# A change to a kernel

A Trainium2 kernel in raw Bass. Each change is traced through the code before it is run; then its result is given, and at the end why.

## The inputs

From the reference program:

~~~python
D_MODEL = 1024
BATCH = 1
SEQ = 1024
DEPTH = 1
MLA_HEADS = 8
QK_NOPE_DIM = 128
QK_ROPE_DIM = 64
V_HEAD_DIM = 128
Q_LORA_RANK = 384
KV_LORA_RANK = 256
MLA_WIDTH = MLA_HEADS * V_HEAD_DIM
QK_HEAD_DIM = QK_NOPE_DIM + QK_ROPE_DIM
ROPE_THETA = 10000.0
ATTN_BLOCK = 128
SSM_HEAD_DIM = 64
SSM_HEADS = 16
SSM_WIDTH = SSM_HEADS * SSM_HEAD_DIM
SSM_GROUPS = 2
SSM_STATE = 128
CONV_WIDTH = 4
CHUNK = 128
CONV_CH = SSM_WIDTH + 2 * SSM_GROUPS * SSM_STATE
MIX_WIDTH = MLA_WIDTH + SSM_WIDTH
IN_SPLITS = (Q_LORA_RANK, KV_LORA_RANK + QK_ROPE_DIM, MLA_WIDTH, CONV_CH, SSM_HEADS, SSM_WIDTH)
IN_WIDTH = sum(IN_SPLITS)
DEEPNORM_ALPHA = (2.0 * DEPTH) ** 0.25
DEEPNORM_BETA = (8.0 * DEPTH) ** -0.25
RMS_EPS = 1e-6
LN_EPS = 1e-5
kernel_name = "hybrid_mla_ssd_parallel_heads_deepnorm_adaln"
_drawn_inputs = setup_inputs
def setup_inputs(seed: int = 0) -> dict:
    key = jax.random.key(seed)
    ks = jax.random.split(key, 20)
    f32 = jnp.float32
    n = lambda k, shape, s: jax.random.normal(k, shape, f32) * s
    L = DEPTH
    dt0 = jnp.exp(jax.random.uniform(ks[12], (L, SSM_HEADS), f32, math.log(1e-3), math.log(1e-1)))
    return {
        "x": jax.random.normal(ks[0], (BATCH, SEQ, D_MODEL), f32),
        "c": jax.random.normal(ks[1], (BATCH, D_MODEL), f32),
        "positions": jnp.broadcast_to(jnp.arange(SEQ, dtype=jnp.int32), (BATCH, SEQ)),
        "w_ada": n(ks[2], (L, D_MODEL, 3 * D_MODEL), 0.5 * D_MODEL ** -0.5),
        "b_ada": n(ks[3], (L, 3 * D_MODEL), 0.02),
        "w_in": n(ks[4], (L, D_MODEL, IN_WIDTH), D_MODEL ** -0.5),
        "q_norm_g": 1.0 + n(ks[5], (L, Q_LORA_RANK), 0.05),
        "w_qb": n(ks[6], (L, Q_LORA_RANK, MLA_HEADS * QK_HEAD_DIM), Q_LORA_RANK ** -0.5),
        "kv_norm_g": 1.0 + n(ks[7], (L, KV_LORA_RANK), 0.05),
        "w_kvb": n(ks[8], (L, KV_LORA_RANK, MLA_HEADS * (QK_NOPE_DIM + V_HEAD_DIM)), KV_LORA_RANK ** -0.5),
        "conv_w": n(ks[9], (L, CONV_WIDTH, CONV_CH), CONV_WIDTH ** -0.5),
        "conv_b": n(ks[10], (L, CONV_CH), 0.02),
        "dt_bias": dt0 + jnp.log(-jnp.expm1(-dt0)),
        "a_log": jnp.log(jax.random.uniform(ks[13], (L, SSM_HEADS), f32, 1.0, 16.0)),
        "d_skip": 1.0 + n(ks[14], (L, SSM_HEADS), 0.1),
        "ssm_norm_g": 1.0 + n(ks[15], (L, SSM_WIDTH), 0.05),
        "w_out": n(ks[16], (L, MIX_WIDTH, D_MODEL), DEEPNORM_BETA * MIX_WIDTH ** -0.5),
        "ln_g": 1.0 + n(ks[17], (L, D_MODEL), 0.05),
        "ln_b": n(ks[18], (L, D_MODEL), 0.02),
    }
def setup_inputs(seed=0):
    import zlib
    import numpy as np
    out = dict(_drawn_inputs(seed))
    spreads = {}
    factors = {'b_ada': 5.685,
     'q_norm_g': 8.0,
     'w_qb': 4.023,
     'kv_norm_g': 8.0,
     'conv_b': 8.0,
     'd_skip': 5.303,
     'ssm_norm_g': 6.446,
     'ln_b': 2.909}
    for name, (base, spread) in spreads.items():
        noise = np.random.default_rng([zlib.crc32(name.encode()), seed]).standard_normal(out[name].shape)
        drawn = base * np.exp(spread * noise) if base else spread * noise
        out[name] = __import__('jax').numpy.asarray(drawn.astype(out[name].dtype))
    for name, factor in factors.items():
        out[name] = (out[name] * factor).astype(out[name].dtype)
    return out
~~~

## The kernel

This version passes the check below. Parts that the changes do not touch are left out, as marked.

~~~python
from contextlib import ExitStack
import numpy as np
import concourse.bass as bass
from concourse import mybir
F32 = mybir.dt.float32
F32R = mybir.dt.float32r
I32 = mybir.dt.int32
ALU = mybir.AluOpType
ACT = mybir.ActivationFunctionType
AX = mybir.AxisListType
P = 128
D = 1024
S = 1024
KT = D // P
HB = 512
NHALF = S // HB
HEADS = 8
ROPE = 64
QW = 192
QLT = 3
KLT = 2
LAT = QLT + KLT
SSM_H = 16
NST = 8
CONVT = 12
TAPS = 4
CHUNKS = S // P
W_KV_ROPE = 640
W_ZATT = 704
W_XBC = 1728
W_DT = 3264
W_ZSSM = 3280
Z_ATT0 = 5
Z_SSM0 = 13
C_CONVW, C_CONVB, C_QG, C_KVG, C_SG, NVEC = 24, 72, 84, 87, 89, 97
ALPHA = 2.0 ** 0.25
RMS_EPS = 1e-6
LN_EPS = 1e-5
SCALE = 192.0 ** -0.5
NEG = -1.0e30
MAGIC = 12582912.0
# ... lines 42 to 44 left out
RT = 4
RING = 4
TURNED = (0, 1, 2, 3, 4, 6, 8, 10)
DT0, AC0 = 64, 96
B0 = 64
R_HI, R_LO, R_SEL, NROPEC = 4, 5, 6, 14
def build_layer(nc, x, c, pos, w_ada, b_ada, w_in, qg, w_qb, kvg, w_kvb, conv_w, conv_b, dt_bias,
                a_log, d_skip, ssmg, w_out, ln_g, ln_b, ropec, out):
    scr = nc.dram_tensor("proj_scratch", [21, P, S], F32).ap()
    scy = nc.dram_tensor("ssm_scratch", [NST, P, S], F32).ap()
    scg = nc.dram_tensor("ssm_gated_scratch", [NST, P, S], F32).ap()
    sco = nc.dram_tensor("attn_scratch", [HEADS, P, S], F32).ap()
    ctx = ExitStack()
    with ctx:
        def at(offset, spec):
            made = []
            for name, shape, dt in spec:
                made.append(nc.alloc_sbuf_tensor_at(name, shape, dt, offset=offset))
                offset += -(-int(np.prod(shape[1:])) * 4 // 32) * 32
            return made, offset
        def sem(name):
            return ctx.enter_context(nc.semaphore(name))
# ... lines 67 to 102 left out
            (f"vl{i}", [P, CHUNKS, P], F32R)])[0] for i in range(2)]
        (rl, pth, ptl, prob, zs, ob), ta_at = at(reg_b + 56 * 1024, [
            ("rl", [P, 2, S], F32), ("pth", [P, CHUNKS, HB], F32R), ("ptl", [P, CHUNKS, HB], F32R),
            ("prob", [P, 2, S], F32), ("zs", [P, S], F32), ("ob", [P, S], F32)])
        (ta, tb, sqa, vt), e = at(ta_at, [("ta", [P, S], F32), ("tb", [P, S], F32), ("sqa", [P, 2, S], F32), ("vt", [P, S], F32)])
        assert e <= top
        MX, OW = HB * 4, D * 4
        slot_at = [reg_a + q * 2 * (MX + OW) for q in range(3)] + [reg_b]
        raw_at = [reg_b + 2 * (MX + OW), reg_b + 3 * (MX + OW), reg_a + 40 * 1024, reg_a + 40 * 1024 + MX + OW]
        mxh, mxl, owh, owl = zip(*[at(o, [(f"mxh{q}", [P, HB], F32R), (f"mxl{q}", [P, HB], F32R), (f"owh{q}", [P, D], F32R),
                                          (f"owl{q}", [P, D], F32R)])[0] for q, o in enumerate(slot_at)])
        mxr, owr = zip(*[at(o, [(f"mxr{q}", [P, HB], F32), (f"owr{q}", [P, D], F32)])[0] for q, o in enumerate(raw_at)])
        (rs,), _ = at(ta_at, [("rs", [P, 2, S], F32)])
        (res, lgb, lbb, yn, bns), e = at(reg_b + 28 * 1024, [
            ("res", [P, CHUNKS, D], F32), ("lgb", [P, D], F32), ("lbb", [P, D], F32), ("yn", [P, RT, D], F32),
            ("bns", [P, CHUNKS, 24], F32)])
        assert e <= ta_at
        bank = [ctx.enter_context(nc.psum_tensor(f"bank{i}", [P, 2, HB], F32)) for i in range(4)]
        def bk(i):
            return bank[i // 2][:, i % 2, :]
        FIRST = (2, 3, 0, 1, 4, 5, 6, 7, 8, 9)
        def unit_at(u, h):
            return FIRST.index(u) if isinstance(h, int) and h == 0 else u
        def unit_bank(u, h):
            if isinstance(h, int) and h == 0:
                return bk(4 + FIRST.index(u) % 4)
            return bk(6) if u in (1, 3) else bk(7)
        HW_PART = (slice(0, 768), slice(768, 1280))
        c_in = sem("c_in")
        vec_in = sem("vec_in")
        small_in = sem("small_in")
        x_in = [sem(f"x_in{k}") for k in range(KT)]
        ada_in = [sem(f"ada_in{q}") for q in range(4)]
        colv_mm = sem("colv_mm")
        colv_ready = sem("colv_ready")
        gate_in = sem("gate_in")
        gate_acc = sem("gate_acc")
        gate_mm = sem("gate_mm")
        gate_ready = sem("gate_ready")
        consts = sem("consts")
        eps_ready = sem("eps_ready")
        ada_acc = sem("ada_acc")
        xt_ready = sem("xt_ready")
        uf_ready = sem("uf_ready")
        u_split = sem("u_split")
        u_split_last = sem("u_split_last")
        mod_mm = sem("mod_mm")
        w_in_sem = [sem("w_raw_in0"), sem("w_raw_in1")]
        w_hi = sem("w_hi")
        w_split = sem("w_split")
        proj_ready = sem("proj_ready")
        proj_evac = sem("proj_evac")
        dt_v = sem("dt_v")
# ... lines 156 to 202 left out
        hp_hi = sem("hp_hi")
        hp_evac = sem("hp_evac")
        qr_swapped = sem("qr_swapped")
        qr_sum = sem("qr_sum")
# ... lines 207 to 215 left out
        pv_ready = sem("pv_ready")
        o_ready = sem("o_ready")
        o_out = sem("o_out")
        z_in = sem("z_in")
# ... lines 220 to 249 left out
            def __init__(self, eng, s):
                self.eng, self.s, self.n, self.base = eng, s, 0, 0
            def link(self, ins):
                ins.then_inc(self.s, 1)
                self.n += 1
                self.eng.wait_ge(self.s, self.base + self.n)
            def loop(self, i, per):
                self.start, self.per = self.n, per
                self.base, self.n = self.start + per * i, 0
            def end(self, count):
                assert self.n == self.per, (self.n, self.per)
                self.base, self.n = 0, self.start + self.per * count
        def shift_right(pool, s):
            pool.wait_ge(gain_ready, s + 1)
            pool.tensor_tensor(yn[:, s % RT, HB:D], yn[:, s % RT, HB:D], lbb[:, HB:D], ALU.add).then_inc(y_final_pool, 1)
        def dt_columns(w):
            return w[:, 0, :, ROPE:P].rearrange("p k (r h) -> p k r h", h=16)
        def u_low(eng, k):
            eng.wait_ge(uf_ready, k + 1)
            return eng.tensor_tensor(ul[:, k, :], uf[:, k % 2, :], uh[:, k, :].bitcast(F32), ALU.subtract)
        def rope_sum(eng, h):
            eng.wait_ge(qr_swapped, 32 * h + 32)
            eng.tensor_tensor(ta[:], ta[:], tb[:], ALU.add).then_inc(qr_sum, 1)
        def rope_low(eng, b, h):
            qr = hd[b][4]
            eng.wait_ge(qr_hi, h + 1)
            eng.tensor_tensor(qr[64:128, :], ta[64:128, :], qr[64:128, :].bitcast(F32),
                              ALU.subtract).then_inc(qr_ready, 1)
        w3 = w_in[0].rearrange("(k p) n -> p k n", p=P)
        @block.sync
        def _(sp):
            sp.dma_start(ccol[:], c[0].rearrange("(p t) -> p t", t=KT)).then_inc(c_in, 16)
            def vectors():
                for dst, src in (
                    (vrow[0:24], b_ada[0].rearrange("(t p) -> t p", p=P)),
                    (vrow[24:72], conv_w[0].rearrange("k (j p) -> (k j) p", p=P)),
                    (vrow[72:84], conv_b[0].rearrange("(t p) -> t p", p=P)),
                    (vrow[84:87], qg[0].rearrange("(t p) -> t p", p=P)),
                    (vrow[87:89], kvg[0].rearrange("(t p) -> t p", p=P)),
                    (vrow[89:97], ssmg[0].rearrange("(t p) -> t p", p=P)),
                ):
                    sp.dma_start(dst, src).then_inc(vec_in, 16)
            def small_inputs():
                for dst, src in (
                    (gate_b[:], b_ada[0, 2 * D:3 * D].partition_broadcast(P)),
                    (dsr[:], d_skip[0].partition_broadcast(P)),
                    (rcst[:], ropec),
                    *[(dst[o:o + 16], src[0].rearrange("(h a) -> h a", a=1))
                      for dst, src in ((dtb, dt_bias), (alg, a_log)) for o in range(DT0, P, 16)],
                ):
                    sp.dma_start(dst, src).then_inc(small_in, 16)
# ... lines 301 to 316 left out
            def address(v):
                return v if isinstance(v, int) else sp.snap(v)
            def load_tile(p, col, wait):
                src = w3[:, :, bass.ds(address(col), P)]
                if wait is not None:
                    sp.wait_ge(w_split, wait)
                sp.dma_start(wraw[:, p], src).then_inc(w_in_sem[p], 16)
            def store_z(tile, p, i):
                dst = scr[bass.ds(address(i), 1)]
                sp.wait_ge(proj_evac, tile)
                sp.dma_start(dst, ost[:, p, :]).then_inc(z_out[p], 16)
            def store_y(i):
                col = address(i * P)
                sp.wait_ge(y_evac, 4 * i + 4)
                sp.dma_start(scy[:, :, bass.ds(col, P)].rearrange("j p l -> p j l"), xd[:]).then_inc(y_out, 16)
# ... lines 332 to 372 left out
            def latent(t):
                sp.wait_ge(w_split, 33 + t if t < 2 else 34)
                if t >= 2:
                    sp.wait_ge(lat_split, t - 1)
                sp.dma_start(wraw[:, t % 2], scr[t].rearrange("p (k n) -> p k n", n=P)).then_inc(lat_in[t % 2], 16)
# ... lines 378 to 393 left out
            def swap_q(h):
                sp.wait_ge(hp_evac, 2 if isinstance(h, int) and h == 0 else 10 * h + 4)
                sp.dma_start(tb[0:64], ta[64:128]).then_inc(qr_swapped, 16)
                sp.dma_start(tb[64:128], ta[0:64]).then_inc(qr_swapped, 16)
            swap_q(0)
            def mixed_and_weights(n):
                q, half, kt = n % RING, n // 16, n % 16
                if n >= RING:
                    sp.wait_ge(e_split, 2 * (n - RING) + 2)
                sp.dma_start(owr[q][:], w_out[0, kt * P:(kt + 1) * P, :]).then_inc(ow_in[q], 16)
                if kt == HEADS - 1:
                    sp.wait_ge(o_out, 16 * HEADS)
                src = sco[kt] if kt < HEADS else scg[kt - HEADS]
                sp.dma_start(mxr[q][:], src[:, half * HB:(half + 1) * HB]).then_inc(mx_in[q], 16)
            def head_io(h, fill):
                if fill and not (isinstance(h, int) and h == HEADS - 2):
                    head_weights(h + 2, h + 2)
                z_att, z_ssm, head = address(h + Z_ATT0), address(h + Z_SSM0), address(h)
                if not isinstance(h, int) or h > 0:
                    sp.wait_ge(o_ready, 2 * h)
                sp.dma_start(zs[:], scr[bass.ds(z_att, 1)]).then_inc(z_in, 16)
                if not fill:
# ... lines 416 to 427 left out
                sp.dma_start(scg[bass.ds(head, 1)], rl[:, 1, :]).then_inc(yg_out, 16)
                sp.wait_ge(o_ready, 2 * h + 2)
                sp.dma_start(sco[bass.ds(head, 1)], ob[:]).then_inc(o_out, 16)
            def store_rows(s):
                sp.wait_ge(y_final, s + 1)
                sp.wait_ge(y_final_pool, s + 1)
                sp.dma_start(out[0, s * P:(s + 1) * P, :], yn[:, s % RT, :]).then_inc(done[s % RT], 16)
# ... lines 435 to 454 left out
        def _(pool):
# ... lines 456 to 466 left out
            def split_tile(p, tile, cols=P):
                pool.wait_ge(w_hi, tile + 1)
                pool.tensor_tensor(wl[:, p, :, 0:cols], wraw[:, p, :, 0:cols], wh[:, p, :, 0:cols].bitcast(F32),
                                   ALU.subtract).then_inc(w_split, 1)
# ... lines 471 to 493 left out
            def weights_low(h, part):
                r = HW_PART[part]
                pool.wait_ge(hw_hi, 2 * h + part + 1)
                pool.tensor_tensor(hwl[:, r], hwr[:, r], hwh[:, r].bitcast(F32), ALU.subtract).then_inc(hw_split, 1)
            for t in range(LAT):
                if t == 2:
                    weights_low(0, 0)
                    weights_low(0, 1)
                hi, lo = (v[:, t, :] if t < QLT else w[:, t - QLT, :] for v, w in ((qlh, ckh), (qll, ckl)))
                pool.wait_ge(lat_hi, t + 1)
                pool.tensor_tensor(lo, wraw[:, t % 2].rearrange("p k n -> p (k n)"), hi.bitcast(F32),
                                   ALU.subtract).then_inc(lat_split, 1)
            def ssm_tile(h, g):
                pool.wait_ge(y_in, 16 * h + 16)
                pool.wait_ge(zy_in, 16 * h + 16)
                pool.tensor_tensor(rl[:, 1, :], rl[:, 1, :], rl[:, 0, :], ALU.mult).then_inc(yg_ready, 1)
                pool.wait_ge(yg_ready, h + 1)
                ch.link(pool.tensor_tensor(rl[:, 0, :], rl[:, 1, :], rl[:, 1, :], ALU.mult))
                pool.tensor_tensor(sqa[:, g, :], sqa[:, g, :], rl[:, 0, :], ALU.add).then_inc(sqa_ready, 1)
            def rope_query(b, h):
                rope_sum(pool, h)
                rope_low(pool, b, h)
                pool.wait_ge(qr_ready, h + 1)
            def fold_gate(n):
                pool.wait_ge(ow_in[n % RING], 16 * (n // RING + 1))
                pool.tensor_tensor(owr[n % RING][:], owr[n % RING][:], gate_b[:], ALU.mult).then_inc(ow_gated, 1)
            def beside_head(h, b):
                weights_low(h + 1, 1)
                ssm_tile(h, 0 if not isinstance(h, int) else h // 4)
                rope_query(1 - b, h + 1)
                if not (isinstance(h, int) and h == HEADS - 2):
                    weights_low(h + 2, 0)
            weights_low(1, 0)
# ... lines 527 to 548 left out
        def _(pe):
            def three(dst, ah, al, bh, bl, start, stop):
                pe.matmul(dst, ah, bh, start=start, stop=False)
                pe.matmul(dst, ah, bl, start=False, stop=False)
                return pe.matmul(dst, al, bh, start=False, stop=stop)
            pe.wait_ge(consts, 4)
            def modulation(k):
                pe.wait_ge(ada_acc, k + 1)
                for part in range(2):
                    mm = pe.matmul(bk(6)[:, 2 * k + part:2 * k + part + 1], acc[:, k % 2, part * P:(part + 1) * P],
                                   ones[:, 0:1], start=True, stop=True)
                mm.then_inc(mod_mm, 1)
            def x_transposes(k):
                pe.wait_ge(x_in[k], 16)
                if k >= 1:
                    pe.wait_ge(uf_ready, k)
                for s in range(CHUNKS):
                    m = pe.transpose(bk(4 + s // 4)[:, (s % 4) * P:(s % 4 + 1) * P],
                                     xin[:, s, k * P:(k + 1) * P], ident[:])
                m.then_inc(xt_ready, 1)
            def proj_mm(p, n, k, start, stop, cols=P):
                r = slice(n * HB, (n + 1) * HB)
                return three(bk(2 * p + n)[0:cols], wh[:, p, k, 0:cols], wl[:, p, k, 0:cols],
                             uh[:, k, r], ul[:, k, r], start, stop)
            x_transposes(0)
# ... lines 574 to 576 left out
            for k in range(KT):
# ... lines 578 to 582 left out
                if k < KT - 2:
                    pe.wait_ge(u_split, k + 1)
                else:
                    pe.wait_ge(u_split_last, k - (KT - 3))
                for p in range(2):
# ... lines 588 to 591 left out
            def proj_tile(p, tile):
                pe.wait_ge(w_split, tile + 1)
                for n in range(NHALF):
                    pe.wait_ge(proj_evac, 2 * tile + n - 3)
                    for k in range(KT):
                        mm = proj_mm(p, n, k, k == 0, k == KT - 1)
                    mm.then_inc(proj_ready, 1)
# ... lines 599 to 617 left out
            def proj_part(p, n, part, tile):
# ... lines 619 to 623 left out
                for k, q in steps:
                    a = wl if q == 2 else wh
                    b = ul if q == 1 else uh
                    mm = pe.matmul(bk(2 * p + n), a[:, p, k, :], b[:, k, n * HB:(n + 1) * HB],
                                   start=(k == 0 and q == 0), stop=(k == KT - 1 and q == 2))
                if part == 2:
                    mm.then_inc(proj_ready, 1)
            def acum_rows(r, c):
                if r == 0:
                    pe.wait_ge(bd_ready, c + 1)
                    pe.wait_ge(xdt_ready, c + 1)
                if r >= 2:
                    pe.wait_ge(arg_ready, 4 * c + r - 1)
                for i in range(2):
                    j = 2 * r + i
                    mm = pe.matmul(bk(4 + r % 2)[:, 2 * i * P:2 * (i + 1) * P], selc[:, j:j + 1].to_broadcast([P, P]),
                                   bd[:].rearrange("p q l -> p (q l)"), start=True, stop=True)
                mm.then_inc(acb_ready, 1)
            def y_round(r, c):
                pe.wait_ge(g_ready, 4 * c + r + 1)
                if r >= 2:
                    pe.wait_ge(y_evac, 4 * c + r - 1)
                for i in range(2):
                    j = 2 * r + i
                    d = bk(6 + r % 2)[:, i * 256:(i + 1) * 256]
                    pe.matmul(d, xdt[:, j * P:(j + 1) * P], dec[:, r % 2, i * 256:(i + 1) * 256], start=True, stop=False)
                    mm = pe.matmul(d, state[:, j * P:(j + 1) * P], cts[:, r % 2, i * 256:(i + 1) * 256],
                                   start=False, stop=True)
                mm.then_inc(y_ready, 1)
            def chunk(c, fills):
                parts = iter([(p, n, part) for p in range(2) for n in range(2) for part in range(3)])
                assert sum(fills) == 12
                def fill(count):
                    for _ in range(count):
                        p, n, part = next(parts)
                        proj_part(p, n, part, 2 * c + 18 + p)
# ... lines 660 to 679 left out
                fill(fills[5])
                y_round(2, c)
                fill(fills[6])
                y_round(3, c)
                fill(fills[7])
                if isinstance(c, int) and c == CHUNKS - 1:
                    return
                pe.wait_ge(xdte_ready, c + 1)
                for g in range(2):
                    mm = pe.matmul(bk(4 + g), bdt[:, B0 + g * P:B0 + (g + 1) * P], xdte[:, g * HB:(g + 1) * HB],
                                   start=True, stop=True)
                mm.then_inc(st_ready, 1)
            chunk(0, (5, 1, 1, 1, 1, 1, 1, 1))
            with pe.Fori(1, CHUNKS - 1) as c:
                chunk(c, (2, 2, 1, 2, 2, 1, 1, 1))
            chunk(CHUNKS - 1, (2, 2, 1, 2, 2, 1, 1, 1))
            pe.wait_ge(lat_split, QLT)
            pe.wait_ge(y_evac, 4 * CHUNKS)
            wq = [t[:, 0:768].rearrange("p (k n) -> p k n", n=256) for t in (hwh, hwl)]
            wk = [t[:, 768:1280].rearrange("p (k n) -> p k n", n=256) for t in (hwh, hwl)]
            def head_proj(u, b, h):
                if isinstance(h, int) and h == 0 and u == 4:
                    pe.wait_ge(lat_split, LAT)
                if unit_at(u, h) in (0, 4):
                    pe.wait_ge(hw_split, 2 * h + u // 4 + 1)
                if not (isinstance(h, int) and h == 0):
                    if u != 1:
                        pe.wait_ge(hp_evac, 10 * h + (0, 0, 1, 2, 3, 5, 6, 7, 8, 9)[u])
                    elif not (isinstance(h, int) and h == 1):
                        pe.wait_ge(o_ready, 2 * h - 2)
                elif u >= 4:
                    pe.wait_ge(hp_evac, max(u - 3, 8 if u >= 8 else 0))
                bk7 = unit_bank(u, h)
                n = u % 2
                r = slice(n * HB, (n + 1) * HB)
                if u < 4:
                    m0 = P * (u // 2)
                    for k in range(QLT):
                        mm = three(bk7, wq[0][:, k, m0:m0 + P], wq[1][:, k, m0:m0 + P], qlh[:, k, r], qll[:, k, r],
                                   k == 0, k == QLT - 1)
                elif u < 8:
                    m0 = P * (u // 2 - 2)
                    for k in range(KLT):
                        mm = three(bk7, wk[0][:, k, m0:m0 + P], wk[1][:, k, m0:m0 + P], ckh[:, k, r], ckl[:, k, r],
                                   k == 0, k == KLT - 1)
                else:
                    for j in range(4):
                        t = 4 * (u - 8) + j
                        mm = pe.transpose(bk7[:, j * P:(j + 1) * P], vt[:, t * P:(t + 1) * P], ident[:])
                mm.then_inc(hp_ready, 1)
            def scores(i, b, h):
                qnh, qnl, knh, knl, qr, _, _ = hd[b]
                if i == 0:
                    pe.wait_ge(qr_ready, h + 1)
                    pe.wait_ge(hp_evac, 10 * h + 8)
                first = isinstance(h, int) and h == 0 and i < 2
                if not first:
                    pe.wait_ge(exp_done, 8 * h + i - 1)
                q = slice(i * P, (i + 1) * P)
                end = (i + 1) * P
                for k0 in range(0, end, HB):
                    n = max(256, min(HB, end - k0))
                    d = bank[i % 2][:, k0 // HB, 0:n]
                    k = slice(k0, k0 + n)
                    pe.matmul(d, qnh[:, q], knh[:, k], start=True, stop=False)
                    pe.matmul(d, qnh[:, q], knl[:, k], start=False, stop=False)
                    pe.matmul(d, qnl[:, q], knh[:, k], start=False, stop=False)
                    pe.matmul(d, qr[:, q], krh[:, k], start=False, stop=False)
                    mm = pe.matmul(d, qr[:, q], krl[:, k], start=False, stop=True)
                mm.then_inc(s_ready, 1)
            def turn_probs(i, h):
                pe.wait_ge(p_ready, 8 * h + i + 1)
                for t0 in range(0, i + 1, 4):
                    n = TURNED[i] + t0 // 4
                    if not (isinstance(h, int) and h == 0 and n < 2):
                        pe.wait_ge(pt_split, 12 * h + n - 1)
                    for t in range(t0, min(i + 1, t0 + 4)):
                        mm = pe.transpose(bk(4 + n % 2)[:, (t - t0) * P:(t - t0 + 1) * P],
                                          prob[:, i % 2, t * P:(t + 1) * P], ident[:])
                    mm.then_inc(pt_ready, 1)
            def values(g, b, h, fill):
                vh, vl = hd[b][5:]
                if g == 0:
                    pe.wait_ge(hp_evac, 10 * h + (14 if fill else 10))
                pe.wait_ge(pt_split, 12 * h + (4, 12)[g])
                if not (isinstance(h, int) and h == 0 and g == 0):
                    pe.wait_ge(o_ready, 2 * h + g)
                last = 4 * g + 3
                for t in range(last + 1):
                    c0 = max(0, t - 4 * g) * P
                    mm = three(bk(6)[:, c0:HB], vh[:, t, :], vl[:, t, :], pth[:, t, c0:HB], ptl[:, t, c0:HB],
                               t == 0, t == last)
                mm.then_inc(pv_ready, 1)
            def gated_sum(u):
                if u == 0:
                    pe.wait_ge(sqa_ready, HEADS)
                    pe.wait_ge(hp_evac, 10 * HEADS)
                else:
                    pe.wait_ge(sr_copied, u)
                pe.matmul(bk(7), ones[:], sqa[:, u // 2, (u % 2) * HB:(u % 2 + 1) * HB], start=True,
                          stop=True).then_inc(sr_mm, 1)
            def out_rows(n, s):
                q, half, kt = n % RING, n // 16, n % 16
                if s == 0:
                    pe.wait_ge(e_split, 2 * n + 2)
                if n == 0:
                    for ready, value in (((exp_done, 63),), ((exp_done, 64),), ((pt_split, 96),),
                                         ((o_ready, 16), (sr_copied, 4)))[s]:
                        pe.wait_ge(ready, value)
                if n == 16:
                    pe.wait_ge(res_ready, s + 1)
                rows = slice(s * P, (s + 1) * P)
                for col in range(2):
                    c = slice(col * HB, (col + 1) * HB)
                    mm = three(bk(2 * s + col), mxh[q][:, rows], mxl[q][:, rows], owh[q][:, c], owl[q][:, c],
                               kt == 0, kt == 15)
                if kt == 15:
                    mm.then_inc(bank_done, 1)
                elif s == RT - 1:
                    mm.then_inc(o_mm, 1)
            def head(h, b, fill):
                for i in range(8):
                    if fill:
                        head_proj(i, 1 - b, h + 1)
                    if i + 2 < 8:
                        scores(i + 2, b, h)
                    if i == 4:
                        values(0, b, h, fill)
                    if not fill and i == 7:
                        for n in range(RING):
                            out_rows(n, 0)
                    turn_probs(i, h)
                if fill:
                    head_proj(8, 1 - b, h + 1)
                    scores(0, 1 - b, h + 1)
                    scores(1, 1 - b, h + 1)
                    head_proj(9, 1 - b, h + 1)
                else:
                    for n in range(RING):
                        out_rows(n, 1)
                values(1, b, h, fill)
            for u in FIRST[:8]:
                head_proj(u, 0, 0)
            pe.wait_ge(proj_evac, 68)
            pe.wait_ge(kr_ready, 1)
            scores(0, 0, 0)
            scores(1, 0, 0)
            for u in FIRST[8:]:
                head_proj(u, 0, 0)
            pe.wait_ge(hp_evac, 10)
            head(0, 0, True)
            with pe.Fori(0, 3) as hp:
                head(2 * hp + 1, 1, True)
                head(2 * hp + 2, 0, True)
            head(7, 1, False)
            for s in (2, 3):
                for n in range(RING):
                    if s == 2:
                        gated_sum(n)
                    out_rows(n, s)
            for n in range(RING, 28):
                for s in range(RT):
                    out_rows(n, s)
# ... lines 843 to 846 left out
        def _(act):
# ... lines 848 to 869 left out
            def high(p, arrived, tile, cols=P):
                act.wait_ge(w_in_sem[p], arrived)
                if not isinstance(tile, int) or tile >= 2:
                    act.wait_ge(proj_ready, 2 * tile - 2)
                act.activation(wh[:, p, :, 0:cols], wraw[:, p, :, 0:cols], ACT.Copy).then_inc(w_hi, 1)
            def evac(tile, p, dst):
                for n in range(NHALF):
                    act.wait_ge(proj_ready, 2 * tile + n + 1)
                    act.activation(dst[:, n * HB:(n + 1) * HB], bk(2 * p + n), ACT.Copy).then_inc(proj_evac, 1)
# ... lines 879 to 892 left out
            for t in range(2, 6):
                evac(t, t % 2, qk[:, t - 1, :])
                high(t % 2, 16 * (t // 2 + 2) + (16 if t % 2 == 0 else 0), t + 2)
                if t == 3:
                    act.wait_ge(csn_arg, 1)
# ... lines 898 to 905 left out
            def conv_tile(j, p, free, before):
                if free:
                    act.wait_ge(conv_done, j - 1)
                evac(j + 6, p, xr[:, p, 3:3 + S])
                high(p, 16 * (j // 2 + 5) + (16 if p == 0 else 0), j + 8)
                if before is not None:
                    act.wait_ge(conv_done, j)
                    act.activation(cx[:, before, :], cx[:, before, :], ACT.Silu).then_inc(silu_done, 1)
# ... lines 914 to 919 left out
            with act.Fori(1, 6) as j2:
                for p in range(2):
                    j = 2 * j2 + p
                    act.wait_ge(conv_done, j - 1)
                    evac(j + 6, p, xr[:, p, 3:3 + S])
                    high(p, 16 * j2 + (96 if p == 0 else 80), j + 8)
                    act.wait_ge(conv_done, j)
                    v = cx[:, bass.ds(j - 1, 1), :]
# ... lines 928 to 930 left out
            def z_half(i, p, n):
                act.wait_ge(proj_ready, 4 * i + 36 + 2 * p + n + 1)
                if n == 0:
                    act.wait_ge(z_out[p], 16 * i + 16)
                act.activation(ost[:, p, n * HB:(n + 1) * HB], bk(2 * p + n), ACT.Silu).then_inc(proj_evac, 1)
            def exp_rows(r, c):
                act.wait_ge(acb_ready, 4 * c + r + 1)
                act.activation(exa[:, r % 2, :], bk(4 + r % 2), ACT.Exp).then_inc(exa_ready, 1)
            def exp_decay(r, c):
                act.wait_ge(arg_ready, 4 * c + r + 1)
                act.activation(dec[:, r % 2, :], dec[:, r % 2, :], ACT.Exp).then_inc(dec_ready, 1)
            def chunk(c, more):
# ... lines 943 to 955 left out
                if more:
                    high(0, 16 * c + 192, 2 * c + 20)
                else:
                    weights_high(0, 0)
                    weights_high(0, 1)
# ... lines 961 to 965 left out
                if more:
                    act.activation(cdv[:, 2, :], cdv[:, 1, :], ACT.Exp).then_inc(dte_ready, 1)
                else:
                    latent_high(3)
                z_half(c, 1, 0)
# ... lines 971 to 975 left out
            def weights_high(h, part):
                r = HW_PART[part]
                if part == 0:
                    act.wait_ge(hw_in, 64 * h + 64)
                if not isinstance(h, int) or h > 0:
                    act.wait_ge(hp_ready, 10 * h - (6, 2)[part])
                act.activation(hwh[:, r], hwr[:, r], ACT.Copy).then_inc(hw_hi, 1)
            def latent_high(t):
                hi = qlh[:, t, :] if t < QLT else ckh[:, t - QLT, :]
                act.wait_ge(lat_in[t % 2], 16 * (t // 2 + 1))
                act.activation(hi, wraw[:, t % 2].rearrange("p k n -> p (k n)"), ACT.Copy).then_inc(lat_hi, 1)
# ... lines 987 to 989 left out
            act.wait_ge(y_evac, 4 * CHUNKS)
            def hi_part(u, b, h):
                qnh, _, knh, _, _, vh, _ = hd[b]
                act.wait_ge(hp_ready, 10 * h + unit_at(u, h) + 1)
                n = u % 2
                r = slice(n * HB, (n + 1) * HB)
                if u < 2:
                    act.activation(qnh[:, r], unit_bank(u, h), ACT.Copy).then_inc(hp_hi, 1)
                elif u in (4, 5):
                    act.activation(knh[:, r], unit_bank(u, h), ACT.Copy).then_inc(hp_hi, 1)
                elif u in (6, 7):
                    if u == 6 and not (isinstance(h, int) and h == 0):
                        act.wait_ge(hp_ready, 10 * h)
                    act.activation(vt[:, r], unit_bank(u, h), ACT.Copy).then_inc(hp_evac, 1)
                elif u >= 8:
                    act.activation(vh[:, 4 * (u - 8):4 * (u - 8) + 4, :], unit_bank(u, h).rearrange("p (t v) -> p t v", v=P),
                                   ACT.Copy).then_inc(hp_hi, 1)
            def qr_high(b, h):
                act.wait_ge(qr_sum, h + 1)
                act.activation(hd[b][4][:], ta[:], ACT.Copy).then_inc(qr_hi, 1)
            def probs(i, b, h):
                act.wait_ge(s_max, 8 * h + i + 1)
                if not (isinstance(h, int) and h == 0 and i < 2):
                    act.wait_ge(pt_ready, 12 * h + (-2, 0, 1, 2, 3, 4, 6, 8)[i])
                n = (i + 1) * P
                act.activation(prob[:, i % 2, 0:n], bank[i % 2][:].rearrange("p a b -> p (a b)")[:, 0:n], ACT.Exp,
                               bias=small[:, 8 + i % 2:9 + i % 2], scale=SCALE,
                               accum_out=small[:, 12 + i % 2:13 + i % 2]).then_inc(exp_done, 1)
            def turned_high(i, h):
                for t0 in range(0, i + 1, 4):
                    n = TURNED[i] + t0 // 4
                    w = min(i + 1, t0 + 4) - t0
                    act.wait_ge(pt_ready, 12 * h + n + 1)
                    if n == 4:
                        act.wait_ge(pv_ready, 2 * h + 1)
                    if n == 0 and not (isinstance(h, int) and h == 0):
                        act.wait_ge(pv_ready, 2 * h)
                    act.activation(pth[:, t0:t0 + w, (i % 4) * P:(i % 4 + 1) * P],
                                   bk(4 + n % 2)[:, 0:w * P].rearrange("p (t q) -> p t q", q=P),
                                   ACT.Copy).then_inc(pt_hi, 1)
            def gated_copy(u):
                act.wait_ge(sr_mm, u + 1)
                act.activation(rs[:, u // 2, (u % 2) * HB:(u % 2 + 1) * HB], bk(7), ACT.Identity, bias=rcst[:, 3:4],
                               scale=1.0 / HB).then_inc(sr_copied, 1)
            def out_high(n):
                q = n % RING
                if n == 0:
                    act.wait_ge(hp_ready, 10 * HEADS)
                if n == 3:
                    act.wait_ge(pv_ready, 2 * HEADS - 2)
                if n >= RING:
                    m = n - RING
                    if m % 16 == 15:
                        act.wait_ge(bank_done, RT)
                    else:
                        act.wait_ge(o_mm, m - m // 16 + 1)
                act.wait_ge(ow_gated, n + 1)
                act.activation(owh[q][:], owr[q][:], ACT.Copy).then_inc(e_hi, 1)
                act.wait_ge(mx_in[q], 16 * (n // RING + 1))
                if n % 16 >= HEADS:
                    act.wait_ge(mx_norm, 8 * (n // 16) + n % 16 - 7)
                act.activation(mxh[q][:], mxr[q][:], ACT.Copy).then_inc(e_hi, 1)
            def head(h, b, fill, more=True):
                for i in range(8):
                    if i + 1 < 8:
                        probs(i + 1, b, h)
                    if fill and i not in (2, 3):
                        if i == 5:
                            qr_high(1 - b, h + 1)
                        hi_part(i, 1 - b, h + 1)
                    turned_high(i, h)
                    if fill and more and i == 6:
                        weights_high(h + 2, 0)
                    if not fill:
                        for n in {4: (0,), 5: (1,), 6: (2, 3)}.get(i, ()):
                            out_high(n)
                if fill:
                    hi_part(8, 1 - b, h + 1)
                    probs(0, 1 - b, h + 1)
                    hi_part(9, 1 - b, h + 1)
                    if more:
                        weights_high(h + 2, 1)
            for u in FIRST:
                if u == 6:
                    qr_high(0, 0)
                if u == 8:
                    weights_high(1, 0)
                    probs(0, 0, 0)
                if u not in (2, 3):
                    hi_part(u, 0, 0)
            weights_high(1, 1)
            head(0, 0, True)
            with act.Fori(0, 2) as hp:
                head(2 * hp + 1, 1, True)
                head(2 * hp + 2, 0, True)
            head(5, 1, True)
            head(6, 0, True, False)
            head(7, 1, False)
            for u in range(4):
                gated_copy(u)
            def gated_root():
                act.wait_ge(sr_inverse, 4)
                act.activation(rs[:].rearrange("p g s -> p (g s)"), rs[:].rearrange("p g s -> p (g s)"), ACT.Sqrt
                               ).then_inc(rs_ready, 1)
            def deviation(s):
                act.wait_ge(stat_ready, s + 1)
                act.activation(bns[:, s, 16:17], bns[:, s, 13:14], ACT.Sqrt, bias=small[:, 20:21]).then_inc(root_ln, 1)
            def centred(s):
                act.wait_ge(var_ready, s + 1)
                if s >= RT:
                    act.wait_ge(done[s % RT], 16)
                act.activation(yn[:, s % RT, :], res[:, s, :], ACT.Identity, bias=bns[:, s, 18:19],
                               scale=bns[:, s, 17:18]).then_inc(norm_ready, 1)
# ... lines 1103 to 1114 left out
        def _(dve):
# ... lines 1116 to 1118 left out
            def scaled_sum(dst, w):
                ch.link(dve.tensor_scalar(dst, w(0), ccol[:, 0:1], None, ALU.mult))
                for t in range(1, KT):
                    ins = dve.scalar_tensor_tensor(dst, w(t), ccol[:, t:t + 1], dst, ALU.mult, ALU.add)
                    if t < KT - 1:
                        ch.link(ins)
                return ins
            for k in range(KT):
                dve.wait_ge(ada_in[k % 4], 32 * (k // 4 + 1))
# ... lines 1128 to 1196 left out
            def conv(j, p, taps, bias, dst):
                dve.wait_ge(proj_evac, 2 * j + 14)
                ch.link(dve.tensor_scalar(dst, xr[:, p, 3:3 + S], taps(3), bias, ALU.mult, ALU.add))
                for k in (2, 1):
                    ch.link(dve.scalar_tensor_tensor(dst, xr[:, p, k:k + S], taps(k), dst, ALU.mult, ALU.add))
                dve.scalar_tensor_tensor(dst, xr[:, p, 0:S], taps(0), dst, ALU.mult, ALU.add).then_inc(conv_done, 1)
# ... lines 1203 to 1208 left out
            for t in range(LAT):
                g = 0 if t < QLT else 1
                dve.scalar_tensor_tensor(qk[:, t, :], qk[:, t, :], colv[:, C_QG + t:C_QG + t + 1], rb[:, g, :],
                                         ALU.mult, ALU.mult).then_inc(lat_ready, 1)
# ... lines 1213 to 1225 left out
            def heads(v, a, b):
                return v.rearrange("p (h l) -> p h l", h=a)
            def ssd_round(r, c):
                g = r // 2
# ... lines 1230 to 1246 left out
            def y_out_round(r, c):
                dve.wait_ge(y_ready, 4 * c + r + 1)
                if r == 0:
                    dve.wait_ge(xd_ready, c + 1)
                v = bk(6 + r % 2).rearrange("p (j l) -> p j l", j=2)
                for q in range(2):
                    rows = slice(64 * q, 64 * q + 64)
                    ins = dve.tensor_tensor(xd[rows, 2 * r:2 * r + 2, :], v[rows, :, q * P:(q + 1) * P],
                                            xd[rows, 2 * r:2 * r + 2, :], ALU.add)
                ins.then_inc(y_evac, 1)
            def chunk(c, more):
# ... lines 1258 to 1278 left out
                if not more:
                    y_out_round(3, c)
                    return
                dve.wait_ge(dte_ready, c + 1)
                dve.wait_ge(xdt_ready, c + 1)
# ... lines 1284 to 1295 left out
            chunk(CHUNKS - 1, False)
            def lo_part(u, b, h):
                qnh, qnl, knh, knl, qr, vh, vl = hd[b]
                n = u % 2
                r = slice(n * HB, (n + 1) * HB)
                order = (0, 1, 4, 5, 8, 9)
                if u in order:
                    dve.wait_ge(hp_hi, 6 * h + order.index(u) + 1)
                if u < 2:
                    dve.tensor_tensor(qnl[:, r], unit_bank(u, h), qnh[:, r].bitcast(F32), ALU.subtract).then_inc(hp_evac, 1)
                elif u < 4:
                    dve.wait_ge(hp_ready, 10 * h + unit_at(u, h) + 1)
                    if u == 2 and not (isinstance(h, int) and h == 0):
                        dve.wait_ge(qr_ready, h)
                    dve.tensor_tensor(ta[:, r], unit_bank(u, h), csn[:, r], ALU.mult).then_inc(hp_evac, 1)
                elif u < 6:
                    dve.tensor_tensor(knl[:, r], unit_bank(u, h), knh[:, r].bitcast(F32), ALU.subtract).then_inc(hp_evac, 1)
                elif u >= 8:
                    t = 4 * (u - 8)
                    dve.tensor_tensor(vl[:, t:t + 4, :], unit_bank(u, h).rearrange("p (t v) -> p t v", v=P),
                                      vh[:, t:t + 4, :].bitcast(F32), ALU.subtract).then_inc(hp_evac, 1)
            def row_max(i, h):
                dve.wait_ge(s_ready, 8 * h + i + 1)
                v = bank[i % 2][:].rearrange("p a b -> p (a b)")
                ch.link(dve.tensor_tensor(v[:, i * P:(i + 1) * P], v[:, i * P:(i + 1) * P], mask_qk[:], ALU.add))
                ch.link(dve.tensor_reduce(small[:, 4 + i % 2:5 + i % 2], v[:, 0:(i + 1) * P], AX.X, ALU.max))
                if not (isinstance(h, int) and h == 0 and i < 2):
                    dve.wait_ge(exp_done, 8 * h + i - 1)
                dve.tensor_scalar(small[:, 8 + i % 2:9 + i % 2], small[:, 4 + i % 2:5 + i % 2], -SCALE, None,
                                  ALU.mult).then_inc(s_max, 1)
            def normalise(i, h):
                dve.wait_ge(exp_done, 8 * h + i + 1)
                ch.link(dve.reciprocal(small[:, 16 + i % 2:17 + i % 2], small[:, 12 + i % 2:13 + i % 2]))
                n = (i + 1) * P
                dve.tensor_scalar(prob[:, i % 2, 0:n], prob[:, i % 2, 0:n], small[:, 16 + i % 2:17 + i % 2], None,
                                  ALU.mult).then_inc(p_ready, 1)
            def turned_low(i, h):
                for t0 in range(0, i + 1, 4):
                    n = TURNED[i] + t0 // 4
                    w = min(i + 1, t0 + 4) - t0
                    dve.wait_ge(pt_hi, 12 * h + n + 1)
                    q = slice((i % 4) * P, (i % 4 + 1) * P)
                    dve.tensor_tensor(ptl[:, t0:t0 + w, q], bk(4 + n % 2)[:, 0:w * P].rearrange("p (t q) -> p t q", q=P),
                                      pth[:, t0:t0 + w, q].bitcast(F32), ALU.subtract).then_inc(pt_split, 1)
            def gate_out(g, h):
                dve.wait_ge(pv_ready, 2 * h + g + 1)
                if g == 0:
                    dve.wait_ge(z_in, 16 * h + 16)
                    if not isinstance(h, int) or h > 0:
                        dve.wait_ge(o_out, 16 * h)
                r = slice(g * HB, (g + 1) * HB)
                dve.tensor_tensor(ob[:, r], bk(6), zs[:, r], ALU.mult).then_inc(o_ready, 1)
            def gated_inverse(u):
                dve.wait_ge(sr_copied, u + 1)
                v = rs[:, u // 2, (u % 2) * HB:(u % 2 + 1) * HB]
                dve.reciprocal(v, v).then_inc(sr_inverse, 1)
            def out_low(n):
                q, half, kt = n % RING, n // 16, n % 16
                if kt >= HEADS:
                    j = kt - HEADS
                    if n == HEADS:
                        dve.wait_ge(rs_ready, 1)
                    dve.wait_ge(mx_in[q], 16 * (n // RING + 1))
                    dve.scalar_tensor_tensor(mxr[q][:], mxr[q][:], colv[:, C_SG + j:C_SG + j + 1],
                                             rs[:, j // 4, half * HB:(half + 1) * HB], ALU.mult,
                                             ALU.mult).then_inc(mx_norm, 1)
                dve.wait_ge(e_hi, 2 * n + 1)
                dve.tensor_tensor(owl[q][:], owr[q][:], owh[q][:].bitcast(F32), ALU.subtract).then_inc(e_split, 1)
                dve.wait_ge(e_hi, 2 * n + 2)
                dve.tensor_tensor(mxl[q][:], mxr[q][:], mxh[q][:].bitcast(F32), ALU.subtract).then_inc(e_split, 1)
            def head(h, b, fill):
                normalise(0, h)
                for i in range(8):
                    if i + 1 < 8:
                        normalise(i + 1, h)
                    if fill:
                        lo_part(i, 1 - b, h + 1)
                    if i + 2 < 8:
                        row_max(i + 2, h)
                    turned_low(i, h)
                    if i == 5:
                        gate_out(0, h)
                    if not fill:
                        for n in {4: (0,), 5: (1,), 6: (2, 3)}.get(i, ()):
                            out_low(n)
                if fill:
                    lo_part(8, 1 - b, h + 1)
                    row_max(0, h + 1)
                    row_max(1, h + 1)
                    lo_part(9, 1 - b, h + 1)
                gate_out(1, h)
            for u in FIRST:
                if u == 4:
                    rope_sum(dve, 0)
                if u == 8:
                    rope_low(dve, 0, 0)
                    row_max(0, 0)
                    row_max(1, 0)
                lo_part(u, 0, 0)
            head(0, 0, True)
            per = 2 * (8 * 2 + 8)
            ch.loop(0, per)
            with dve.Fori(0, 3) as hp:
                ch.base, ch.n = ch.start + per * hp, 0
                head(2 * hp + 1, 1, True)
                head(2 * hp + 2, 0, True)
            ch.end(3)
            head(7, 1, False)
            def residual(s):
                dve.wait_ge(bank_done, s + 1)
                return dve.scalar_tensor_tensor(res[:, s, :], res[:, s, :], ALPHA,
                                                bank[s % RT][:].rearrange("p a b -> p (a b)"), ALU.mult, ALU.add)
            def statistics(s):
                ch.link(dve.bn_stats(bns[:, s, 0:6], res[:, s, 0:HB]))
                ch.link(dve.bn_stats(bns[:, s, 6:12], res[:, s, HB:D]))
                dve.bn_aggr(bns[:, s, 12:14], bns[:, s, 0:12]).then_inc(stat_ready, 1)
            def scales(s):
                dve.wait_ge(root_ln, s + 1)
                ch.link(dve.reciprocal(bns[:, s, 17:18], bns[:, s, 16:17]))
                dve.scalar_tensor_tensor(bns[:, s, 18:19], bns[:, s, 12:13], -1.0, bns[:, s, 17:18], ALU.mult,
                                         ALU.mult).then_inc(var_ready, 1)
            def gain(s):
                dve.wait_ge(norm_ready, s + 1)
                dve.tensor_tensor(yn[:, s % RT, :], yn[:, s % RT, :], lgb[:], ALU.mult).then_inc(gain_ready, 1)
                dve.wait_ge(gain_ready, s + 1)
                dve.tensor_tensor(yn[:, s % RT, 0:HB], yn[:, s % RT, 0:HB], lbb[:, 0:HB], ALU.add).then_inc(y_final, 1)
# ... lines 1422 to 1444 left out
_INS = ["x", "c", "positions", "w_ada", "b_ada", "w_in", "q_norm_g", "w_qb", "kv_norm_g", "w_kvb", "conv_w", "conv_b",
        "dt_bias", "a_log", "d_skip", "ssm_norm_g", "w_out", "ln_g", "ln_b"]
def constants():
    half = ROPE // 2
    inv = (np.float32(1.0) / np.power(np.float32(10000.0), np.arange(half, dtype=np.float32) / np.float32(half))).astype(np.float32)
    phase = np.repeat([np.pi / 2, np.pi / 2, np.pi, 0.0], half)
    t = np.zeros((P, NROPEC), np.float32)
    t[:, 0], t[:, 1], t[:, 2], t[:, 3] = np.tile(inv, 4), phase, phase / (2 * np.pi), RMS_EPS
    t[0:16, R_HI], t[16:32, R_HI], t[16:32, R_LO] = 1.0, -1.0, 1.0
    for j in range(8):
        for block in range(2):
            head = 2 * j + block
            t[[32 * block + head, 32 * block + 16 + head], R_SEL + j] = 1.0
    return t
def kernel(**inputs):
    import concourse.bacc as bacc
# ... lines 1461 to 1463 left out
    for name in _INS:
        a = np.ascontiguousarray(inputs[name])
        arrays[f"in_{name}"] = a
        args.append(nc.dram_tensor(f"in_{name}", a.shape, mybir.dt.from_np(a.dtype), kind="ExternalInput").ap())
    arrays["in_constants"] = constants()
    args.append(nc.dram_tensor("in_constants", [P, NROPEC], F32, kind="ExternalInput").ap())
    args.append(nc.dram_tensor("out_0", [1, S, D], F32, kind="ExternalOutput").ap())
    build_layer(nc, *args)
    r = run_bass_kernel_spmd(nc, [arrays], core_ids=[0])
    return r.results[0]["out_0"]
~~~

## The check

Each version is built for the chip and then run in the instruction-level simulator with its race detector on. The run must end, and the outputs must be finite and agree with the reference within bounds. A version can fail by a data race, a semaphore race, a deadlock, NaN or inf, wrong values, a read of memory that it has not written, or a refusal by the build. The simulator fills memory that was never written with NaN and refuses most reads of bytes that still belong to an earlier tile. The race detector takes semaphore waits and drains, with what follows from them, as order. Queue order serves between TensorE's matmuls and transposes, except in the row-tile case below; on another engine it does not order a compute instruction's write after an earlier compute instruction's read, whatever the distance. It also counts as data races, when nothing orders them, two engines on one PSUM bank and 32-partition quadrant, reads included; two matmuls from different row tiles of one tiling mode into one bank and quadrant; and two Pool instructions in which different Q7 cores both read or both write the same 16 partitions, the cores being counted from each operand's start partition. A wait on an engine's compute instruction covers its earlier compute instructions. Most reads of SBUF or PSUM bytes last written under another tensor's name are refused, padding included.

## Change 1, to the kernel above

~~~diff
--- before.py
+++ after.py
@@ -126,7 +126,7 @@
         def unit_bank(u, h):
             if isinstance(h, int) and h == 0:
                 return bk(4 + FIRST.index(u) % 4)
-            return bk(6) if u in (1, 3) else bk(7)
+            return bk(6) if u in (1, 3, 9) else bk(7)
         HW_PART = (slice(0, 768), slice(768, 1280))
         c_in = sem("c_in")
         vec_in = sem("vec_in")
@@ -703,7 +703,9 @@
                 if unit_at(u, h) in (0, 4):
                     pe.wait_ge(hw_split, 2 * h + u // 4 + 1)
                 if not (isinstance(h, int) and h == 0):
-                    if u != 1:
+                    if u == 9:
+                        pe.wait_ge(o_ready, 2 * h - 1)
+                    elif u != 1:
                         pe.wait_ge(hp_evac, 10 * h + (0, 0, 1, 2, 3, 5, 6, 7, 8, 9)[u])
                     elif not (isinstance(h, int) and h == 1):
                         pe.wait_ge(o_ready, 2 * h - 2)
@@ -764,6 +766,8 @@
                 pe.wait_ge(pt_split, 12 * h + (4, 12)[g])
                 if not (isinstance(h, int) and h == 0 and g == 0):
                     pe.wait_ge(o_ready, 2 * h + g)
+                if g == 1 and fill:
+                    pe.wait_ge(hp_evac, 10 * h + 20)
                 last = 4 * g + 3
                 for t in range(last + 1):
                     c0 = max(0, t - 4 * g) * P
@@ -811,9 +815,9 @@
                     turn_probs(i, h)
                 if fill:
                     head_proj(8, 1 - b, h + 1)
+                    head_proj(9, 1 - b, h + 1)
                     scores(0, 1 - b, h + 1)
                     scores(1, 1 - b, h + 1)
-                    head_proj(9, 1 - b, h + 1)
                 else:
                     for n in range(RING):
                         out_rows(n, 1)
@@ -1065,8 +1069,8 @@
                             out_high(n)
                 if fill:
                     hi_part(8, 1 - b, h + 1)
+                    hi_part(9, 1 - b, h + 1)
                     probs(0, 1 - b, h + 1)
-                    hi_part(9, 1 - b, h + 1)
                     if more:
                         weights_high(h + 2, 1)
             for u in FIRST:
@@ -1380,9 +1384,9 @@
                             out_low(n)
                 if fill:
                     lo_part(8, 1 - b, h + 1)
+                    lo_part(9, 1 - b, h + 1)
                     row_max(0, h + 1)
                     row_max(1, h + 1)
-                    lo_part(9, 1 - b, h + 1)
                 gate_out(1, h)
             for u in FIRST:
                 if u == 4:
~~~

### Trace

1. Hunks in order.
- `unit_bank`: for h other than the integer 0, unit 9 moves from bk(7) to bk(6).
- `head_proj`: unit 9 waits `o_ready` 2h-1 instead of `hp_evac` 10h+9.
- `values`: g = 1 with `fill` adds a wait on `hp_evac` 10h+20.
- PE `head`: unit 9 moves ahead of `scores(0)` and `scores(1)` of the next head.
- ACT `head`: `hi_part(9)` moves ahead of `probs(0)`.
- DVE `head`: `lo_part(9)` moves ahead of the two `row_max` calls.

2. Who holds bk(6) in `head(h)` with fill? In PE order: units 1 and 3 of h+1, `values(0)` at i = 4, unit 9 of h+1, then `values(1)`. `values(0)` waits `hp_evac` 10h+14, so units 0 to 3 are evacuated. `gate_out(0, h)` reads bk(6) and brings `o_ready` to 2h+1. Unit 9 is called with h+1, so it waits 2(h+1)-1 = 2h+1.
- h = 0: wait 1, met by the first `gate_out`.
- h = 3: wait 7, six from heads 0 to 2 and one from `gate_out(0, 3)`.
- h = 6: wait 13, twelve plus one.

Only DVE raises `o_ready`, in its program order, so no other increment can meet the wait. The write of unit 9 follows the read.

3. Can `values(1, h)` overwrite unit 9 too early? Evacuation is ACT `hi_part(9)` (`hp_hi`), then DVE `lo_part(9)`, which waits `hp_hi` 6(h+1)+6 and raises `hp_evac` to 10(h+1)+10 = 10h+20. The new wait takes that value: 20 at h = 0, 50 at h = 3, 80 at h = 6. DVE finishing implies the ACT read, so neither engine is still on the bank. `head(7)` has fill false and skips the new wait, but its `values(0)` waited 70+10 = 80.

4. Unit 1 of the following head takes bk(6) next. With its argument h+2 it waits `o_ready` 2h+2, which is `gate_out(1, h)`. The exemption for integer 1 is the first use after head 0's setup, where `pe.wait_ge(hp_evac, 10)` precedes `head(0, 0, True)`.

5. What did the removed `hp_evac` 10h+9 protect? It held unit 9 until unit 8 left bk(7). Unit 9 now writes another bank, and the PSUM collision rule in the Trainium skill is per bank and quadrant, so DVE or ACT on bk(7) beside PE on bk(6) is legal. The next writer of bk(7) is unit 0 of the following head, waiting for all ten evacuations; after head 7 it is `gated_sum(0)`, waiting `hp_evac` 80. Both cover unit 8.

6. Unit 9 transposes `vt` tiles 4 to 7, written by ACT in `hi_part(7)`. Does anything still order that? Unit 8 precedes it on PE and waits `hp_evac` 10h+8, its own h; units 0 to 7 are then evacuated, and 8 and 9 cannot count yet. TensorE matmuls start in program order, so unit 9 follows that wait. The next write of `vt`, `hi_part(6)`, waits `hp_ready` 10h of its own head, which includes unit 9.

7. Are `vh` and `vl` of buffer 1-b free at the earlier point? Their last reader is `values(1, h-1)`, `pv_ready` 2h. ACT waited that in `turned_high` at n = 0 (for h = 0 there is no earlier reader), and DVE in `gate_out(1, h-1)`.

8. Does the reordering make a cycle? PE at unit 9 needs `gate_out(0, h)`, issued by DVE at i = 5 from `values(0)`, already issued by PE at i = 4. Its `z_in` and `o_out` needs look back to the earlier head's output; `head_io` is partly left out, but printed lines wait `o_ready` 2h before loading `zs`. ACT then needs `hp_ready` 10h+20, raised before PE waits in `scores(0)`. DVE needs `hp_hi` from ACT, issued before `probs(0)`. PE's `hp_evac` 10h+20 needs only `lo_part(9)`, ahead of `row_max`. No loop closes.

9. Counts. `hp_ready`, `hp_hi` and `hp_evac` keep the order 8 then 9. `scores(0)` waits 10(h+1)+8, already met. `ch` links stay 16 + 8 per head, matching `per`. `weights_high(h + 2, 1)` waits `hp_ready` 10h+18, and `hwh` is not read by units 8 and 9.

10. `probs(0, h+1)` still has explicit waits for `prob` slot 0 (`pt_ready` 12h+10, the two groups of i = 6) and `s_max`; `row_max(0)` keeps `exp_done` 8h+7. Nothing rested on the old place of unit 9.

11. No fault remains. The riskiest access is unit 9 writing bk(6) between the two `values` results; `pe.wait_ge(o_ready, 2 * h - 1)` closes its front and `pe.wait_ge(hp_evac, 10 * h + 20)` its back. The forecast is a pass.

Verdict before the run: it passes the check (chance of passing: 95 in 100).

### Result

The version passed the check.

## Why change 1 passed

A near version deadlocked:

~~~text
DeadlockException: Deadlock detected!
simulate(): machine quiescent with 37 timeline(s) still parked — deadlock:
  core 0 I-2232: parked on SemWait { wait: SyncWait { sync_type: semaphore, id: 186, ant_name: Some("hp_evac"), wait_mode: sem_ge_imm, wait_value: Some(20), wait_reg: None }, receive_overhead_ns: 29 }
  core 0 I-403: parked on SemWait { wait: SyncWait { sync_type: semaphore, id: 199, ant_name: Some("o_ready"), wait_mode: sem_ge_imm, wait_value: Some(2), wait_reg: None }, receive_overhead_ns: 0 }
[cut]
~~~

From that version to this one:

~~~diff
--- before.py
+++ after.py
@@ -767,5 +767,5 @@
                 if not (isinstance(h, int) and h == 0 and g == 0):
                     pe.wait_ge(o_ready, 2 * h + g)
-                elif fill:
+                if g == 1 and fill:
                     pe.wait_ge(hp_evac, 10 * h + 20)
                 last = 4 * g + 3
~~~

The weak point is bk(6), which now holds unit 9 of the next head between the two `values` results. Its front is `pe.wait_ge(o_ready, 2 * h - 1)`: called with h+1 this asks 2h+1, met only after `gate_out(0, h)` has read bk(6). Its back is `if g == 1 and fill:` with `hp_evac` 10h+20, which `lo_part(9)` reaches after ACT's copy, so `values(1)` cannot overwrite the unit early. By then unit 9 is already issued, so the wait can be met.

The near version wrote `elif fill:` under `if not (isinstance(h, int) and h == 0 and g == 0):`. That branch runs only for h = 0, g = 0, at i = 4 of head 0. There PE asks `hp_evac` 20 after issuing only units 0 to 4 of head 1, so the count can reach at most 10 + 5 = 15, and the later units stand behind the wait on the same queue. The message's `hp_evac` wait of 20 is this one. The `o_ready` wait of 2 is likely SP's `sp.wait_ge(o_ready, 2 * h + 2)` at h = 0, starved by the missing `values`. The near form also gave g = 1 no `hp_evac` wait at all; that hazard was not run. The rule comes from the code: an in-order queue cannot wait for work it issues later.

On a chip. No chip run of this version is shown, and a pass in the simulator leaves that open.

The trace in hindsight. The forecast was right. Step 3 decided it, with steps 2 and 8: the wait of 10h+20 gives 20, 50 and 80 at h = 0, 3 and 6, and `lo_part(9)` supplies it before `row_max`. Recounted, unit 9's wait is 1, 7 and 13 at those heads, unit 8's is 10h+8 of its own head, and `per` is 48, two heads of 16 + 8 links. Step 8 noted that `head_io` is partly left out; the pass settles that doubt for the simulator, showing no cycle through the unseen lines.

To carry over. When a unit moves into a PSUM bank shared with accumulations, check a wait on each side of it. For each wait on an in-order queue, also count what has been issued before it in the branch and trip that really run it.
